# A change to a kernel

A Trainium2 kernel in raw Bass. Each change is traced through the code before it is run; then its result is given, and at the end why.

## The inputs

From the reference program:

~~~python
D_MODEL = 1024
BATCH = 1
SEQ = 128
DEPTH = 1
DEC_BATCH = 1
DEC_SEQ = 256
PAST_LEN = 128
GRID_W = 64
HEAD_DIM = 64
ATTN_HEADS = 8
KV_HEADS = 2
GQA_GROUP = ATTN_HEADS // KV_HEADS
ATTN_WIDTH = ATTN_HEADS * HEAD_DIM
KV_WIDTH = KV_HEADS * HEAD_DIM
ATTN_IN = ATTN_WIDTH + 2 * KV_WIDTH
ATTN_SCALE = HEAD_DIM ** -0.5
Q_BLOCK = 128
ROPE_THETA = 10000.0
ROPE_HALF = HEAD_DIM // 2
ROPE_FREQS = ROPE_HALF // 2
RWKV_HEAD = 64
RWKV_HEADS = 8
RWKV_WIDTH = RWKV_HEADS * RWKV_HEAD
DECAY_RANK = 64
ICLR_RANK = 64
GATE_RANK = 128
RWKV_SIZES = (RWKV_WIDTH, RWKV_WIDTH, RWKV_WIDTH, DECAY_RANK, DECAY_RANK, ICLR_RANK, ICLR_RANK, GATE_RANK)
RWKV_IN = 3 * RWKV_WIDTH + 2 * DECAY_RANK + 2 * ICLR_RANK + GATE_RANK
D_IN = ATTN_IN + RWKV_IN
MIX_WIDTH = ATTN_WIDTH + RWKV_WIDTH
DECAY_SCALE = 0.606531
GN_EPS = 64e-5
N_EXPERTS = 64
TOP_K = 6
N_GROUPS = 8
TOPK_GROUPS = 4
EXPERT_FF = 256
SHARED_FF = 256
ROUTED_SCALE = 2.5
EPS = 1e-6
f32 = jnp.float32
~~~

The reference program's inputs, by name, type and shape:

~~~text
x_prompt: float32 [1, 128, 1024]
x_sample: float32 [1, 256, 1024]
c: float32 [1, 1024]
cache_k: float32 [1, 1, 128, 2, 64]
cache_v: float32 [1, 1, 128, 2, 64]
state_rwkv: float32 [1, 1, 2, 8, 64, 64]
c_ctx: float32 [1024]
w_ada: float32 [1, 1024, 6144]
b_ada: float32 [1, 6144]
g_pre_mix: float32 [1, 1024]
g_post_mix: float32 [1, 1024]
g_pre_ffn: float32 [1, 1024]
g_post_ffn: float32 [1, 1024]
w_in: float32 [1, 1024, 2688]
w_out: float32 [1, 1024, 1024]
q_gain: float32 [1, 64]
k_gain: float32 [1, 64]
mu_prev: float32 [1, 1920]
mu_next: float32 [1, 1920]
decay_w0: float32 [1, 2, 512]
decay_w2: float32 [1, 2, 64, 512]
iclr_a0: float32 [1, 2, 512]
iclr_a2: float32 [1, 2, 64, 512]
gate_g2: float32 [1, 128, 512]
k_k: float32 [1, 512]
k_a: float32 [1, 512]
r_k: float32 [1, 8, 64]
lnx_g: float32 [1, 512]
lnx_b: float32 [1, 512]
router_w: float32 [1, 1024, 64]
router_b: float32 [1, 64]
expert_wg: float32 [1, 64, 1024, 256]
expert_wu: float32 [1, 64, 1024, 256]
expert_wd: float32 [1, 64, 256, 1024]
shared_wg: float32 [1, 1024, 256]
shared_wu: float32 [1, 1024, 256]
shared_wd: float32 [1, 256, 1024]
~~~

## The kernel

This version passes the check below. Parts that the changes do not touch are left out, as marked.

~~~python
from contextlib import ExitStack
import numpy as np
import concourse.bass as bass
from concourse import mybir
F32 = mybir.dt.float32
I32 = mybir.dt.int32
U32 = mybir.dt.uint32
ALU = mybir.AluOpType
ACT = mybir.ActivationFunctionType
AX = mybir.AxisListType
P = 128
D = 1024
KC = D // P
TT = 3
T = TT * P
NQ = 4
AIN = 768
NCH = 4
NZ = 15
DECAY_SCALE = 0.606531
GN_EPS = 64e-5
EPS = 1e-6
LEVELS = (2, 4, 8, 16, 32, 64)
E_N = 64
TOP_K = 6
ROUTED_SCALE = 2.5
FF = 256
BIG = 1 << 20
NB = E_N // 4
OVER = P * E_N
C_GPRE, C_QG, C_KG, C_MP, C_MN, C_W0, C_A0, C_KK, C_KA, C_RK = 0, 8, 9, 10, 25, 40, 48, 56, 60, 64
C_N = 68
CONSTS = [("ident", P), ("blk", P), ("nm0", P), ("nm1", P), ("st0", P), ("st1", P), ("in0", P),
          ("in1", P), ("ones", P), ("hm0", 384), ("hm1", 384), ("bones", 2), ("nscale", 1),
          ("nbias", 1), ("eps", 1), ("gneps", 1)]
EARLY = [("cos", T), ("sin", T), ("rot", P), ("dup0", P), ("dup1", P), ("hsum", 9 * 18), ("hbc", 9 * P)]
def offsets(parts):
    out, at = {}, 0
    for name, n in parts:
        out[name] = (at, n)
        at += n
    return out, at
OFF_C, N_C = offsets(CONSTS)
OFF_E, N_E = offsets(EARLY)
# ... lines 45 to 95 left out
Z_ORDER = [10, 11, 12, 13, 14, 5, 6, 7, 8, 9, 0, 1, 2, 3, 4]
CHUNKS = [(AIN + 10 * P, 5), (AIN + 5 * P, 5), (AIN, 5), (0, 6)]
I_DI, I_ATT, I_V, I_END = 15, 31, 36, 37
BLOCKS = ((0, 1, 2), (0, 2, 1))
def rep(ap, n):
    return ap.unsqueeze(1).to_broadcast([ap.shape[0], n, ap.shape[1]])
def wide(ap, n):
    return ap.unsqueeze(2).to_broadcast([ap.shape[0], ap.shape[1], n])
def program(nc, A, O):
    ctx = ExitStack()
    with ctx:
        def sb(name, cols, dt=F32, parts=P):
            return ctx.enter_context(nc.sbuf_tensor(name, [parts, cols], dt))
        names = {}
        def sem(name):
            if name not in names:
                names[name] = ctx.enter_context(nc.semaphore(name))
            return names[name]
        ps = ctx.enter_context(nc.psum_tensor("ps", [P, 8, 512], F32))
# ... lines 115 to 117 left out
        modrow = sb("modrow", 2 * 512)
        adarow = sb("adarow", 2 * 1024)
        small = sb("small", 685)
        arena = sb("arena", 43312)
        def cst(n):
            o, w = OFF_C[n]
            return const[:, o:o + w]
        def erl(n):
            o, w = OFF_E[n]
            return early[:, o:o + w]
        def ar(at, n):
            return arena[:, at:at + n]
        def sm(at, n=1):
            return small[:, at:at + n]
        w2d, w2a, g2 = (early[:, N_E + 512 * i:N_E + 512 * i + 512] for i in range(3))
        res = early[:, 0:3 * D].rearrange("p (t n) -> p t n", t=TT)
        R3, R4 = 21552, 33840
# ... lines 135 to 141 left out
        X = [ar(1024 * d, 1024).rearrange("p (u t) -> p u t", u=8) for d in range(2)]
        LT = [ar(2048 + 1024 * d, 1024).rearrange("p (u t) -> p u t", u=8) for d in range(2)]
        Y = [ar(4096 + 1024 * d, 1024).rearrange("p (u t) -> p u t", u=8) for d in range(2)]
        MT = [ar(6144 + 1024 * d, 1024).rearrange("p (u t) -> p u t", u=8) for d in range(2)]
        RB = [ar(8192 + 1024 * d, 1024).rearrange("p (u t) -> p u t", u=8) for d in range(2)]
        RK = [ar(10240 + 1024 * d, 1024).rearrange("p (u t) -> p u t", u=8) for d in range(2)]
# ... lines 148 to 157 left out
        Sp = [ar(19504 + 512 * d, 512).rearrange("p (j t) -> p j t", j=4) for d in range(2)]
        bktok = [ar(s, 1024).rearrange("p (a t) -> p a t", a=8) for s in (20528, 16944)]
        rwT = ar(18480, 1536).rearrange("p (a t) -> p a t", a=4)
        ring = [ar(R3 + 4096 * i, 4096).rearrange("p (c n) -> p c n", c=KC) for i in range(3)]
        aM, bM, kM, rM = (ar(R3 + 3072 * i, 3072).rearrange("p (a t) -> p a t", a=8) for i in range(4))
        xin = ar(R4, 3072).rearrange("p (t n) -> p t n", t=3)
        zs = ar(R4, 5760).rearrange("p (a t) -> p a t", a=NZ)
        SD = [ar(R4 + 512 * d, 512).rearrange("p (j t) -> p j t", j=4) for d in range(2)]
# ... lines 166 to 177 left out
        MB = ar(4096, 6144).rearrange("p (a s n) -> p a s n", a=3, s=2)
        h2 = ar(12336, 3072).rearrange("p (t n) -> p t n", t=3)
        h2T = ar(15408, 3072).rearrange("p (c t) -> p c t", c=KC)
        wtmp = ar(R4 + 4096, 512)
        csil = sm(0, 16).rearrange("p (c s) -> p c s", s=2)
        cvec = sm(16, 16)
        mcol = sm(32, 32).rearrange("p (a s c) -> p a s c", a=2, s=2)
        Acol = sm(64, 16).rearrange("p (s c) -> p s c", s=2)
        ss, rstd = sm(80, 3), sm(83, 3)
# ... lines 187 to 195 left out
        zero = sm(684).to_broadcast([P, P])
        mod_d = nc.dram_tensor("mod_scratch", [2, 6 * D], F32).ap()
        h2_d = nc.dram_tensor("h2_scratch", [T, D], F32).ap()
# ... lines 199 to 201 left out
        def s13(u):
            return slot13[u].rearrange("p (c n) -> p c n", c=KC)
        def sd(u):
            return slotd[u].rearrange("p (c n) -> p c n", c=2)
# ... lines 206 to 239 left out
        def gate(u):
            return ix[u][:, 2:3].bitcast(F32)
        yk_d = nc.dram_tensor("expert_rows", [T * TOP_K, D], F32).ap()
        list_d = nc.dram_tensor("slot_lists", [T * E_N, 4], I32).ap()
        def cc(at, n=1):
            return col[:, at:at + n]
        win = A["w_in"].rearrange("(p c) n -> p c n", c=KC)
        wada = A["w_ada"].rearrange("(p c) n -> p c n", c=KC)
        w_chunk = [ar(chunk_at[i], KC * P * n).rearrange("p (c n) -> p c n", c=KC)
                   for i, (_, n) in enumerate(CHUNKS)]
        def by(eng, out, in0, in1):
            return eng.tensor_tensor(out.rearrange("p (b t) -> p b t", b=3), in0.rearrange("p (b t) -> p b t", b=3),
                                     in1, ALU.mult)
        block = ctx.enter_context(nc.Block())
        @block.sync
        def _(sp):
            sp.dma_start(cvec, A["cvec"]).then_inc(sem("d_cvec"), 16)
            def ada(n):
                if n >= 3:
                    sp.wait_ge(sem("ada_ps"), n - 2)
                if n >= 2:
                    sp.wait_ge(sem("mod_ev"), n - 1)
                sp.dma_start(ring[n % 3], wada[:, :, n * 512:(n + 1) * 512]).then_inc(sem(f"d_ada{n % 3}"), 16)
                sp.dma_start(adarow[0:2, (n % 2) * 1024:(n % 2 + 1) * 1024],
                             A["adarows"][n, :].partition_broadcast(2)).then_inc(sem(f"d_ada{n % 3}"), 16)
            def chunk(i):
                c0, n = CHUNKS[i]
                sp.dma_start(w_chunk[i], win[:, :, c0:c0 + n * P]).then_inc(sem(f"d_win{i}"), 16)
            ada(0)
            ada(1)
            for t in range(TT):
                sp.dma_start(xin[:, t, :], A["x"][t * P:(t + 1) * P, :]).then_inc(sem("d_x"), 16)
            sp.dma_start(const[:, :], A["c_main"]).then_inc(sem("d_const"), 16)
            sp.dma_start(col[:, :], A["cols"]).then_inc(sem("d_const"), 16)
            for n in range(2, 8):
                ada(n)
            chunk(0)
            sp.dma_start(early[:, 0:N_E], A["c_early"]).then_inc(sem("d_early"), 16)
            sp.dma_start(w2d, A["decay_w2"]).then_inc(sem("d_early"), 16)
# ... lines 279 to 281 left out
            sp.dma_start(cv, A["cache_v"]).then_inc(sem("d_early"), 16)
            for i in range(1, 4):
                chunk(i)
            for n in range(8, 12):
                ada(n)
            sp.wait_ge(sem("kown"), 1)
            sp.dma_start(O["cache_k"], kown).then_inc(sem("d_out"), 16)
            sp.wait_ge(sem("z_act"), I_END)
            sp.dma_start(O["cache_v"], vown[:, 0, :]).then_inc(sem("d_out"), 16)
            sp.wait_ge(sem("zero"), 5)
            for d in range(2):
                for h in range(2):
# ... lines 294 to 298 left out
            for i, n in enumerate(("lnx_g", "lnx_b")):
                sp.dma_start(lnx[:, i, :], A[n].partition_broadcast(P)).then_inc(sem("d_lnx"), 16)
            for d in range(2):
                sp.wait_ge(sem("st_out"), d + 1)
# ... lines 303 to 308 left out
            sp.dma_start(woR, wo[:, 4:8, :]).then_inc(sem("d_wo"), 16)
            sp.wait_ge(sem("o_ps"), 6)
            sp.dma_start(woA, wo[:, 0:4, :]).then_inc(sem("d_wo"), 16)
            for a, sec in enumerate((2, 4, 3)):
                for s in range(2):
                    sp.dma_start(MB[:, a, s, :], mod_d[s, sec * D:(sec + 1) * D].partition_broadcast(P)
                                 ).then_inc(sem("d_mb"), 16)
# ... lines 316 to 323 left out
            sp.dma_start(rec.rearrange("p k w -> p (k w)"), A["c_rec"]).then_inc(sem("d_route"), 16)
            sp.dma_start(rbias, A["router_b"].partition_broadcast(P)).then_inc(sem("d_route"), 16)
            for t in range(TT):
                sp.wait_ge(sem("h2"), t + 1)
                sp.dma_start(h2_d[t * P:(t + 1) * P, :], h2[:, t, :]).then_inc(sem("d_h2"), 16)
            def load_expert(u, e, it):
                sp.dma_start(slot13[u], A["w13"][e]).then_inc(sem(f"d_we{u}"), 16)
                sp.dma_start(slotd[u], A["wd"][e]).then_inc(sem(f"d_we{u}"), 16)
# ... lines 332 to 349 left out
                        sp.wait_ge(sem("over"), (e + b * E_N + 1) * 11)
# ... lines 351 to 366 left out
        @block.gpsimd
        def _(pool):
            pool.memset(sm(684), 0.0).then_inc(sem("zero"), 1)
            def store_mod(n):
                pool.wait_ge(sem("mod_ev"), n + 1)
                pool.dma_start(mod_d[:, n * 512:(n + 1) * 512],
                               modrow[0:2, (n % 2) * 512:(n % 2 + 1) * 512]).then_inc(sem(f"mod_st{n % 2}"), 16)
            for n in range(4):
                store_mod(n)
            pool.wait_ge(sem("mod_st0"), 32)
            pool.wait_ge(sem("mod_st1"), 32)
            for a in range(2):
                for s in range(2):
                    pool.dma_start(mcol[:, a, s, :], mod_d[s, a * D:(a + 1) * D].rearrange("(p c) -> p c", c=KC)
                                   ).then_inc(sem("d_mcol"), 16)
            for n in range(4, 12):
                store_mod(n)
            pool.wait_ge(sem("ei"), 1)
            pool.wait_ge(sem("hb_ev"), 9)
            pool.wait_ge(sem("rope"), 6)
            for dj in range(8):
                ins = pool.tensor_tensor(bM[:, dj, :], aic[:, dj, :], kkb[:, dj % 4, :], ALU.mult)
            ins.then_inc(sem("zero"), 1)
            pool.wait_ge(sem("zero"), 2)
            for d in range(2):
                for j in range(4):
# ... lines 393 to 396 left out
                    ins = by(pool, rM[:, dj, :], zs[:, j, :], e[:, :, 1:P + 1] if d == 0 else iv[:, :, 0:P])
            ins.then_inc(sem("zero"), 1)
            pool.wait_ge(sem("prep"), 4)
            pool.wait_ge(sem("bon_ev"), 1)
            pool.wait_ge(sem("zero"), 3)
            for d in range(2):
                pool.memset(SD[d], 0.0).then_inc(sem("zero"), 1)
            pool.wait_ge(sem("mod_st0"), 96)
            pool.wait_ge(sem("mod_st1"), 96)
            pool.dma_start(list_d, A["c_list"]).then_inc(sem("d_list"), 16)
            pool.wait_ge(sem("sh_up"), 1)
            pool.tensor_tensor(hid[0], sgl[0], sgl[1], ALU.mult).then_inc(sem("sh_hid"), 1)
# ... lines 409 to 416 left out
            for b in range(4):
                pool.memset(xg[b], 0.0).then_inc(sem("zero"), 1)
            pool.wait_ge(sem("d_list"), 16 * (TT * TOP_K + 1))
            pool.dma_start(lists, list_d.rearrange("(b p e) w -> p b e w", b=3, p=P)).then_inc(sem("d_list"), 16)
            pool.wait_ge(sem("d_list"), 16 * (TT * TOP_K + 2))
            pool.wait_ge(sem("d_h2"), 48)
            pool.wait_ge(sem("zero"), 9)
            n_ix = sem("ix")
            last_token, last_row = pool.to_reg(T - 1), pool.to_reg(T * TOP_K - 1)
# ... lines 426 to 438 left out
            def rows(u, e, it, first):
                if not first:
                    pool.wait_ge(sem(f"d_sc{u}"), 16 * it)
                    pool.sem_inc(sem("go"), 1)
                pool.tensor_copy(ix[u], lists[:, 0, bass.ds(e, 1), :].rearrange("p e w -> p (e w)")).then_inc(n_ix, 1)
            def scatter(u, e):
                pool.wait_ge(sem("d_list"), 16 * (TT * TOP_K + 2))
                pool.wait_ge(n_ix, e * 2 + 4)
                pool.wait_ge(sem("yv"), e + 1)
                pool.wait_ge(sem("ya"), e + 1)
                pool.sem_inc(sem("go"), 1)
                pool.indirect_dma_start(out=yk_d, out_offset=bass.IndirectOffsetOnAxis(ap=ix[u][:, 0:1], axis=0),
                                        in_=yb[u % 2], in_offset=None, bounds_check=last_row,
                                        oob_is_err=False).then_inc(sem(f"d_sc{u}"), 16)
# ... lines 453 to 482 left out
                                         ).then_inc(sem("over"), 1)
                        pool.wait_ge(sem("d_h2"), 48)
                        pool.wait_ge(sem("over"), n * 11 + 1)
# ... lines 486 to 490 left out
                        pool.wait_ge(sem("over"), n * 11 + 10)
# ... lines 492 to 496 left out
                        pool.sem_inc(sem("over"), 1)
            pool.sem_inc(sem("scat"), 1)
        @block.scalar
        def _(act):
            n_own = [0]
            def own(ins):
                n_own[0] += 1
                ins.then_inc(sem("act_own"), 1)
                act.wait_ge(sem("act_own"), n_own[0])
            act.wait_ge(sem("d_cvec"), 16)
            act.activation(csil.rearrange("p c s -> p (c s)"), cvec, ACT.Silu).then_inc(sem("csil"), 1)
            act.wait_ge(sem("d_x"), 48)
            for t in range(TT):
                if t:
# ... lines 511 to 514 left out
            act.wait_ge(sem("d_const"), 32)
            act.activation(rstd, ss, ACT.Sqrt, scale=1.0 / D, bias=cst("eps")).then_inc(sem("rt"), 1)
            act.wait_ge(sem("acol"), 1)
            for t in range(TT):
                act.wait_ge(sem("xt_ps"), 2 * t + 2)
# ... lines 520 to 524 left out
            def z(i):
                act.wait_ge(sem("z_ps"), i + 1)
                b = ps[:, 2 + i % 6, 0:T]
                if i < I_DI:
                    j = Z_ORDER[i]
                    act.wait_ge(sem("c1"), 1)
                    ins = act.activation(zs[:, j, :], b, ACT.Copy, scale=c1[:, j:j + 1])
                elif i < I_ATT:
                    a, dj = divmod(i - I_DI, 8)
                    ins = act.activation((wdec, aic)[a][:, dj, :], b, ACT.Sigmoid, bias=cc((C_W0, C_A0)[a] + dj))
                elif i < I_V:
                    ins = act.activation(raw[:, i - I_ATT, :], b, ACT.Copy)
                else:
                    ins = act.activation(vown.rearrange("p a t -> p (a t)"), b, ACT.Copy)
                ins.then_inc(sem("z_act"), 1)
# ... lines 540 to 544 left out
            for i in range(10, I_ATT):
                z(i)
            act.wait_ge(sem("z_act"), I_ATT)
            act.activation(wdec.rearrange("p a t -> p (a t)"), wdec.rearrange("p a t -> p (a t)"), ACT.Exp,
                           scale=-DECAY_SCALE).then_inc(sem("decay"), 1)
# ... lines 550 to 559 left out
            act.activation(rs18, ps[0:18, 0, 0:T], ACT.Sqrt, scale=cst("nscale")[0:18, :],
                           bias=cst("nbias")[0:18, :]).then_inc(sem("nrm"), 1)
            act.wait_ge(sem("ko_ps"), 1)
            act.activation(kown, ps[:, 7, 0:P], ACT.Copy).then_inc(sem("kown"), 1)
# ... lines 564 to 671 left out
            def silu(u, e):
                act.wait_ge(sem("gu_ps"), e + 1)
                if not (isinstance(e, int) and e < 2):
                    act.wait_ge(sem("hid"), e - 1)
                act.activation(sgl[u % 2], ps[:, 2 + u % 2, 0:FF], ACT.Silu).then_inc(sem("sg"), 1)
            def tokens_t(u, e):
                act.wait_ge(sem("xt2"), e + 1)
                if not (isinstance(e, int) and e < 2):
                    act.wait_ge(sem("gu_ps"), e - 1)
                act.activation(xgT[u % 2][:, 4:8, :].rearrange("p c t -> p (c t)"), ps[:, 1, :], ACT.Copy
                               ).then_inc(sem("xta"), 1)
            def out_half(u, e, it):
                act.wait_ge(sem("dn_ps"), e + 1)
                act.wait_ge(sem("ix"), e * 2 + 4)
                if not (isinstance(e, int) and e < 2):
                    act.wait_ge(sem(f"d_sc{(u + 2) % 4}"), 16 * (it + (1 if u >= 2 else 0)))
                act.activation(yb[u % 2][:, 512:1024], ps[:, 6, :], ACT.Copy, scale=gate(u)).then_inc(sem("ya"), 1)
            def hidden_t(u, e):
                act.wait_ge(sem("at2"), e + 1)
                if not (isinstance(e, int) and e < 2):
                    act.wait_ge(sem("dn_ps"), e - 1)
                act.activation(hidT[u % 2].rearrange("p c t -> p (c t)"), ps[:, 4, 0:2 * P], ACT.Copy
                               ).then_inc(sem("hta"), 1)
            def expert(u, e, it, last=False):
                silu(u, e)
                if not last:
                    tokens_t((u + 1) % 4, e + 1)
                if not (isinstance(e, int) and e == 0):
                    out_half((u + 3) % 4, e - 1, it - (1 if u == 0 else 0))
                hidden_t(u, e)
# ... lines 702 to 712 left out
            with act.If(flag > 0):
                for b in range(2):
                    with act.Fori(0, E_N) as e:
                        n = e + b * E_N
                        act.wait_ge(sem("over"), n * 11 + 2)
                        act.activation(xgT[0].rearrange("p c t -> p (c t)"),
                                       ps[:, 0:2, :].rearrange("p a n -> p (a n)"), ACT.Copy).then_inc(sem("over"), 1)
                        act.wait_ge(sem("over"), n * 11 + 4)
                        act.activation(sgl[0], ps[:, 2, 0:FF], ACT.Silu).then_inc(sem("over"), 1)
                        act.wait_ge(sem("over"), n * 11 + 7)
                        act.activation(hidT[0].rearrange("p c t -> p (c t)"), ps[:, 4, 0:2 * P], ACT.Copy
                                       ).then_inc(sem("over"), 1)
                        act.wait_ge(sem("over"), n * 11 + 9)
                        act.activation(yb[0], ps[:, 5:7, :].rearrange("p a n -> p (a n)"), ACT.Copy, scale=gate(0)
                                       ).then_inc(sem("over"), 1)
# ... lines 728 to 735 left out
        def _(dve):
            n_own = [0]
            def own(ins):
                n_own[0] += 1
                ins.then_inc(sem("dve_own"), 1)
                dve.wait_ge(sem("dve_own"), n_own[0])
            told = {}
            def tell(ins, name):
                told[name] = told.get(name, 0) + 1
                ins.then_inc(sem(name), 1)
                dve.wait_ge(sem(name), told[name])
            def mod(n):
                sec = n // 2
                dve.wait_ge(sem("ada_ps"), n + 1)
                dve.wait_ge(sem(f"d_ada{n % 3}"), 32 * (n // 3 + 1))
                if n >= 2:
                    dve.wait_ge(sem(f"mod_st{n % 2}"), 16 * (n // 2))
                out = modrow[0:2, (n % 2) * 512:(n % 2 + 1) * 512]
                b = adarow[0:2, (n % 2) * 1024:(n % 2) * 1024 + 512]
                g = adarow[0:2, (n % 2) * 1024 + 512:(n % 2) * 1024 + 1024]
                if sec in (0, 1, 3):
                    tell(dve.tensor_tensor(out, ps[0:2, n % 2, :], b, ALU.add), "mod_ev")
                else:
                    own(dve.tensor_tensor(out, ps[0:2, n % 2, :], b, ALU.add))
                    tell(dve.scalar_tensor_tensor(out=out, in0=out, scalar=1.0 if sec == 4 else 0.0, in1=g,
                                                  op0=ALU.add, op1=ALU.mult), "mod_ev")
            mod(0)
            mod(1)
            dve.wait_ge(sem("rt"), 1)
            own(dve.reciprocal(rstd, rstd))
            for t in range(TT):
                tell(dve.tensor_scalar(xin[:, t, :], xin[:, t, :], rstd[:, t:t + 1], None, ALU.mult), "xn")
            own(dve.tensor_tensor(c1, cc(C_MP, 15), cc(C_MN, 15), ALU.add))
            tell(dve.tensor_scalar(c1, c1, -1.0, 1.0, ALU.mult, ALU.add), "c1")
            own(dve.tensor_scalar(ka1, cc(C_KA, 4), -1.0, 1.0, ALU.mult, ALU.add))
            for n in range(2, 8):
                mod(n)
            dve.wait_ge(sem("d_mcol"), 64)
            for s in range(2):
                ins = dve.scalar_tensor_tensor(out=Acol[:, s, :], in0=mcol[:, 1, s, :], scalar=1.0,
                                               in1=cc(C_GPRE, 8), op0=ALU.add, op1=ALU.mult)
            tell(ins, "acol")
            for t in range(TT):
                dve.wait_ge(sem("xt_ps"), 2 * t + 1)
# ... lines 780 to 784 left out
            def shift(i):
                j = Z_ORDER[i]
                b = ps[:, 2 + i % 6, :]
                dve.wait_ge(sem("z_act"), i + 1)
                for m, off in ((C_MP, -1), (C_MN, 1)):
                    for lo, hi in ((0, P), (P, T)):
                        a, e = (lo + 1, hi) if off < 0 else (lo, hi - 1)
                        ins = dve.scalar_tensor_tensor(out=zs[:, j, a:e], in0=b[:, a + off:e + off],
                                                       scalar=cc(m + j), in1=zs[:, j, a:e],
                                                       op0=ALU.mult, op1=ALU.add)
                        if (m, lo) == (C_MN, P):
                            tell(ins, "z_dve")
                        else:
                            own(ins)
            for i in range(15):
                shift(i)
            mod(8)
            mod(9)
            dve.wait_ge(sem("decay"), 1)
            dve.wait_ge(sem("zero"), 1)
            for d in range(2):
                for j in range(4):
# ... lines 807 to 816 left out
                    own(dve.tensor_copy(scS[:, 3 * dj:3 * dj + 3], first))
                    own(dve.tensor_copy(scE[:, 3 * dj:3 * dj + 3], last))
            dve.sem_inc(sem("ei"), 1)
            mod(10)
            mod(11)
            dve.wait_ge(sem("nrm"), 2)
            dve.reciprocal(rs18, rs18).then_inc(sem("nrm"), 1)
            for j in range(9):
# ... lines 825 to 844 left out
            def prep(j):
                for d in range(2):
                    dj = 4 * d + j
                    a, e, iv = aic[:, dj, :], Ebuf[:, dj], Ibuf[:, dj]
                    own(dve.tensor_scalar(tmp[d], a, cc(C_KA + j), ka1[:, j:j + 1], ALU.mult, ALU.add))
                    own(dve.tensor_tensor(tmp[d], tmp[d], zs[:, 4 + j, :], ALU.mult))
                    e0, i1 = e[:, :, 0:P], iv[:, :, 1:P + 1]
                    own(by(dve, kM[:, dj, :], tmp[d], i1 if d == 0 else e0))
                own(dve.tensor_tensor(tmp[0], tmp[0], tmp[1], ALU.add))
                tell(dve.scalar_tensor_tensor(out=zs[:, 4 + j, :], in0=tmp[0], scalar=cc(C_RK + j),
                                              in1=zs[:, j, :], op0=ALU.mult, op1=ALU.mult), "prep")
# ... lines 856 to 961 left out
            dve.wait_ge(sem("d_mb"), 144)
# ... lines 963 to 1030 left out
            own(dve.tensor_reduce(flagc[0:1, :], ps[0:1, 1, 0:P], AX.X, ALU.max))
            dve.tensor_scalar(flagi, flagc[0:1, :], float(OVER), None, ALU.is_ge).then_inc(sem("route"), 1)
            def hidden(u, e):
                dve.wait_ge(sem("sg"), e + 1)
                if not (isinstance(e, int) and e < 2):
                    dve.wait_ge(sem("at2"), e - 1)
                dve.tensor_tensor(hid[u % 2], sgl[u % 2], ps[:, 2 + u % 2, FF:2 * FF], ALU.mult
                                  ).then_inc(sem("hid"), 1)
            def tokens_t(u, e):
                dve.wait_ge(sem("xt2"), e + 1)
                if not (isinstance(e, int) and e < 2):
                    dve.wait_ge(sem("gu_ps"), e - 1)
                dve.tensor_copy(xgT[u % 2][:, 0:4, :].rearrange("p c t -> p (c t)"), ps[:, 0, :]
                                ).then_inc(sem("xtv"), 1)
            def out_half(u, e, it):
                dve.wait_ge(sem("dn_ps"), e + 1)
                dve.wait_ge(sem("ix"), e * 2 + 4)
                if not (isinstance(e, int) and e < 2):
                    dve.wait_ge(sem(f"d_sc{(u + 2) % 4}"), 16 * (it + (1 if u >= 2 else 0)))
                dve.tensor_scalar(yb[u % 2][:, 0:512], ps[:, 5, :], gate(u), None, ALU.mult).then_inc(sem("yv"), 1)
            def expert(u, e, it, last=False):
                hidden(u, e)
                if not last:
                    tokens_t((u + 1) % 4, e + 1)
                if not (isinstance(e, int) and e == 0):
                    out_half((u + 3) % 4, e - 1, it - (1 if u == 0 else 0))
# ... lines 1057 to 1072 left out
                        dve.wait_ge(sem("over"), n * 11 + 5)
                        dve.tensor_tensor(hid[0], sgl[0], ps[:, 2, FF:2 * FF], ALU.mult).then_inc(sem("over"), 1)
            def total(t):
                for k in range(TOP_K):
                    dve.wait_ge(sem(f"d_yk{t}{2 * k // TOP_K}"), 16)
                    ins = dve.tensor_tensor(ysh[:, t, :], ysh[:, t, :], yk[t][:, k * D:(k + 1) * D], ALU.add)
                    own(ins) if k < TOP_K - 1 else tell(ins, "moe")
            def final(t):
                s = min(t, 1)
                dve.wait_ge(sem("xrt"), TT + t + 1)
                own(dve.reciprocal(rx[:, t:t + 1], rx[:, t:t + 1]))
                own(dve.scalar_tensor_tensor(out=ysh[:, t, :], in0=ysh[:, t, :], scalar=rx[:, t:t + 1],
                                             in1=Gf[:, s, :], op0=ALU.mult, op1=ALU.mult))
                tell(dve.tensor_tensor(res[:, t, :], res[:, t, :], ysh[:, t, :], ALU.add), "fin")
# ... lines 1087 to 1094 left out
        def _(pe):
            ident = cst("ident")
            def mm(out, lhsT, rhs, start=True, stop=True):
                return pe.matmul(out, lhsT, rhs, start=start, stop=stop, skip_group_check=True)
            def tr(out, in_, n=P):
                return pe.transpose(out, in_, ident[0:n, 0:n])
            def ada(n):
                if n == 0:
                    pe.wait_ge(sem("csil"), 1)
                pe.wait_ge(sem(f"d_ada{n % 3}"), 32 * (n // 3 + 1))
                if n >= 2:
                    pe.wait_ge(sem("mod_ev"), n - 1)
                for c in range(KC):
                    ins = mm(ps[0:2, n % 2, :], csil[:, c, :], ring[n % 3][:, c, :], c == 0, c == KC - 1)
                ins.then_inc(sem("ada_ps"), 1)
            def z(i):
                b = ps[:, 2 + i % 6, :]
                if i >= 6:
                    pe.wait_ge(sem("z_act"), i - 5)
                    if i - 6 < NZ:
                        pe.wait_ge(sem("z_dve"), i - 5)
                if i < I_DI or I_ATT <= i < I_V:
                    if i < I_DI:
                        ch, n = divmod(i, 5)
                        if ch == 0:
                            n = i
                    else:
                        ch, n = 3, i - I_ATT
                    pe.wait_ge(sem(f"d_win{ch}"), 16)
                    for c in range(KC):
                        ins = mm(b[:, 0:T], w_chunk[ch][:, c, n * P:(n + 1) * P], hT[:, c, :], c == 0, c == KC - 1)
                elif i < I_ATT:
                    a, dj = divmod(i - I_DI, 8)
                    d, j = divmod(dj, 4)
                    pe.wait_ge(sem("d_early"), 96)
                    pe.wait_ge(sem("lowr"), 1)
                    r = slice(64 * d, 64 * d + 64)
                    ins = mm(b[:, 0:T], (w2d, w2a)[a][r, j * P:(j + 1) * P], zs[r, 12 + a, :])
                else:
                    for t in range(TT):
                        for c in range(KC):
                            ins = mm(b[:, t * P:(t + 1) * P], hT[:, c, t * P:(t + 1) * P],
                                     w_chunk[3][:, c, 5 * P:6 * P], c == 0, c == KC - 1)
                ins.then_inc(sem("z_ps"), 1)
            for n in range(8):
                ada(n)
            pe.wait_ge(sem("d_const"), 32)
            for t in range(TT):
                pe.wait_ge(sem("xn"), t + 1)
# ... lines 1144 to 1146 left out
                        k = 4 * hf + c
                        ins = tr(ps[:, 2 + 2 * t + hf, c * P:(c + 1) * P], xin[:, t, k:D:KC])
                    ins.then_inc(sem("xt_ps"), 1)
            pe.wait_ge(sem("ht_dve"), 3)
            pe.wait_ge(sem("ht_act"), 3)
            for i in range(I_ATT):
                z(i)
            ada(8)
            ada(9)
            for i in range(I_ATT, I_END):
                z(i)
            ada(10)
            ada(11)
            pe.wait_ge(sem("sq"), 9)
            pe.wait_ge(sem("mod_ev"), 12)
            hsum = erl("hsum").rearrange("p (j m) -> p j m", j=9)
            hbc = erl("hbc").rearrange("p (j m) -> p j m", j=9)
            for j in range(9):
# ... lines 1165 to 1168 left out
            for j in range(9):
                if j >= 6:
                    pe.wait_ge(sem("hb_ev"), j - 5)
                mm(ps[:, 2 + j % 6, 0:T], hbc[0:18, j, :], rs18).then_inc(sem("hb_ps"), 1)
            for j in range(5):
                pe.wait_ge(sem("hb_ev"), j + 1)
                if j >= 2:
                    pe.wait_ge(sem("rp_ev"), j - 1)
                mm(ps[:, j % 2, 0:T], erl("rot"), raw[:, j, :]).then_inc(sem("rp_ps"), 1)
            pe.wait_ge(sem("hb_ev"), 9)
            for t in range(TT):
# ... lines 1180 to 1183 left out
            tr(ps[:, 7, 0:P], raw[:, 4, 0:P])
            tr(ps[:, 7, P:2 * P], ck).then_inc(sem("ko_ps"), 1)
            pe.wait_ge(sem("rope"), 6)
            pe.wait_ge(sem("kown"), 2)
            for kv in range(2):
                mm(ps[:, 2 + kv, :], erl(f"dup{kv}"), kall).then_inc(sem("dup_ps"), 1)
            for t in range(TT):
                pe.wait_ge(sem("vt_ev"), t + 1)
                mm(ps[:, 4 + t, :], zs[:, 14, t * P:(t + 1) * P], g2).then_inc(sem("vt_ps"), 1)
            pe.wait_ge(sem("dup_ev"), 2)
            pe.wait_ge(sem("rp_ev"), 5)
# ... lines 1195 to 1226 left out
            pe.wait_ge(sem("prep"), 4)
            pe.wait_ge(sem("zero"), 3)
            pe.wait_ge(sem("at_ev"), 6)
            for p in range(3):
# ... lines 1231 to 1299 left out
                    pe.wait_ge(sem("sp"), 2)
# ... lines 1301 to 1346 left out
            def project(t, half):
                src, w = ((attnT, woA), (rwT, woR))[half]
                for hf in range(2):
                    for c in range(4):
                        ins = mm(ps[:, 2 * t + hf, :], src[:, c, t * P:(t + 1) * P],
                                 w[:, c, hf * 512:(hf + 1) * 512], half == 0 and c == 0, half == 1 and c == 3)
                return ins
# ... lines 1354 to 1363 left out
            def logits(t):
                pe.wait_ge(sem("ht2_ev"), 2 * t + 2)
                for c in range(KC):
                    ins = mm(ps[:, 0, t * E_N:(t + 1) * E_N], h2T[:, c, t * P:(t + 1) * P], rwv[:, c, :],
                             c == 0, c == KC - 1)
                return ins
            def transposed(t):
                pe.wait_ge(sem("h2"), t + 1)
                for hf in range(2):
                    if t:
                        pe.wait_ge(sem("ht2_ev"), 2 * (t - 1) + hf + 1)
                    for c in range(4):
                        ins = tr(ps[:, 6 + hf, c * P:(c + 1) * P], h2[:, t, 4 * hf + c:D:KC])
                    ins.then_inc(sem("ht2_ps"), 1)
            def up(bank, xT, w, name):
                for c in range(KC):
                    ins = mm(ps[:, bank, :], xT[:, c, :], w[:, c, :], c == 0, c == KC - 1)
                ins.then_inc(sem(name), 1)
            def hid_t(bank, h, name):
                for c in range(2):
                    ins = tr(ps[:, bank, c * P:(c + 1) * P], h[:, c:FF:2])
                ins.then_inc(sem(name), 1)
            def down(bank, hT_, w, name):
                for hf in range(2):
                    for c in range(2):
                        ins = mm(ps[:, bank + hf, :], hT_[:, c, :], w[:, c, hf * 512:(hf + 1) * 512], c == 0, c == 1)
                ins.then_inc(sem(name), 1)
            def positions():
                pe.wait_ge(sem("route"), 3)
                for t in range(TT):
                    b = ps[:, 1, t * E_N:(t + 1) * E_N]
                    ins = mm(b, cst("st0"), emask[:, t, :], True, t == 0)
                    for s in range(t):
                        ins = mm(b, cst("ones"), emask[:, s, :], False, s == t - 1)
                ins.then_inc(sem("route"), 1)
# ... lines 1399 to 1424 left out
            pe.wait_ge(sem("route"), 6)
            tr(ps[0:1, 1, 0:P], flagc).then_inc(sem("route"), 1)
            pe.wait_ge(sem("route"), 8)
            pe.wait_ge(sem("sh_y"), TT)
            def tokens_t(u, e, it):
                pe.wait_ge(sem(f"d_xg{u}"), 16 * (it + 1))
                if not (isinstance(e, int) and e == 0):
                    pe.wait_ge(sem("xtv"), e)
                    pe.wait_ge(sem("xta"), e)
                for c in range(KC):
                    ins = tr(ps[:, c // 4, (c % 4) * P:(c % 4 + 1) * P], xg[u][:, c:D:KC])
                ins.then_inc(sem("xt2"), 1)
# ... lines 1437 to 1449 left out
            def finish(u, e, it):
                pe.wait_ge(sem("hta"), e + 1)
                if not (isinstance(e, int) and e == 0):
                    pe.wait_ge(sem("yv"), e)
                    pe.wait_ge(sem("ya"), e)
                down(5, hidT[u % 2], sd(u), "dn_ps")
# ... lines 1456 to 1475 left out
                        ins.then_inc(sem("over"), 1)
                        pe.wait_ge(sem("over"), n * 11 + 3)
                        pe.wait_ge(sem("d_ov"), (n + 1) * 32)
                        up(2, xgT[0], s13(0), "over")
                        pe.wait_ge(sem("over"), n * 11 + 6)
                        hid_t(4, hid[0], "over")
                        pe.wait_ge(sem("over"), n * 11 + 8)
                        down(5, hidT[0], sd(0), "over")
def host_layout(inputs):
    f = {k: np.ascontiguousarray(np.asarray(v)) for k, v in inputs.items()}
    main, early = constant_arrays()
    def tiles(v, n):
        return v.reshape(n, P).T
# ... lines 1489 to 1496 left out
        tiles(f["k_k"][0], 4), tiles(f["k_a"][0], 4), tiles(f["r_k"][0], 4)], 1)
    zero = np.zeros(D, np.float32)
    gains = np.stack([zero, zero, f["g_post_mix"][0], zero, f["g_pre_ffn"][0], f["g_post_ffn"][0]])
    a["adarows"] = np.stack([f["b_ada"][0].reshape(12, 512), gains.reshape(12, 512)], 1).reshape(12, 1024)
    a["w_ada"], a["w_in"], a["w_out"] = f["w_ada"][0], f["w_in"][0], f["w_out"][0]
    a["decay_w2"] = f["decay_w2"][0].reshape(P, 512)
    a["iclr_a2"] = f["iclr_a2"][0].reshape(P, 512)
    a["gate_g2"] = f["gate_g2"][0]
# ... lines 1505 to 1514 left out
    a["c_iota"] = np.tile(np.arange(E_N, dtype=np.float32), (P, 1))
# ... lines 1516 to 1520 left out
    a["c_list"] = np.tile(np.array([BIG, BIG, 0, 0], np.int32), (T * E_N, 1))
    return {k: np.ascontiguousarray(v) for k, v in a.items()}
OUTS = [("y", (T, D)), ("cache_k", (P, P)), ("cache_v", (P, P)), ("state", (2, 2, 64, 4, 64))]
def kernel(**inputs):
# ... lines 1525 to 1527 left out
    arrays, ins, outs = {}, {}, {}
    for name, a in host_layout(inputs).items():
        arrays[f"in_{name}"] = a
        ins[name] = nc.dram_tensor(f"in_{name}", a.shape, mybir.dt.from_np(a.dtype), kind="ExternalInput").ap()
    for name, shape in OUTS:
        outs[name] = nc.dram_tensor(f"out_{name}", shape, F32, kind="ExternalOutput").ap()
# ... lines 1534 to 1540 left out
~~~

## The check

Each version is built for the chip and then run in the instruction-level simulator with its race detector on. The run must end, and the outputs must be finite and agree with the reference within bounds. A version can fail by a data race, a semaphore race, a deadlock, NaN or inf, wrong values, a read of memory that it has not written, or a refusal by the build. The simulator fills memory that was never written with NaN and refuses most reads of bytes that still belong to an earlier tile.

## Change 1, to the kernel above

~~~diff
--- before.py
+++ after.py
@@ -158,7 +158,10 @@
         Sp = [ar(19504 + 512 * d, 512).rearrange("p (j t) -> p j t", j=4) for d in range(2)]
         bktok = [ar(s, 1024).rearrange("p (a t) -> p a t", a=8) for s in (20528, 16944)]
         rwT = ar(18480, 1536).rearrange("p (a t) -> p a t", a=4)
-        ring = [ar(R3 + 4096 * i, 4096).rearrange("p (c n) -> p c n", c=KC) for i in range(3)]
+        NRING = 6
+        ring = [ar(R3 + 2048 * i, 2048) for i in range(NRING)]
+        mod_a, ada_a = ar(R4 + 3072, 512), ar(R4 + 3584, 512)
+        plus = sm(0)
         aM, bM, kM, rM = (ar(R3 + 3072 * i, 3072).rearrange("p (a t) -> p a t", a=8) for i in range(4))
         xin = ar(R4, 3072).rearrange("p (t n) -> p t n", t=3)
         zs = ar(R4, 5760).rearrange("p (a t) -> p a t", a=NZ)
@@ -179,8 +182,8 @@
         h2 = ar(12336, 3072).rearrange("p (t n) -> p t n", t=3)
         h2T = ar(15408, 3072).rearrange("p (c t) -> p c t", c=KC)
         wtmp = ar(R4 + 4096, 512)
-        csil = sm(0, 16).rearrange("p (c s) -> p c s", s=2)
-        cvec = sm(16, 16)
+        csil = sm(300, 256).rearrange("p (c m) -> p c m", m=32)
+        cvec = sm(16, 16).rearrange("p (c s) -> p c s", s=2)
         mcol = sm(32, 32).rearrange("p (a s c) -> p a s c", a=2, s=2)
         Acol = sm(64, 16).rearrange("p (s c) -> p s c", s=2)
         ss, rstd = sm(80, 3), sm(83, 3)
@@ -244,7 +247,6 @@
         def cc(at, n=1):
             return col[:, at:at + n]
         win = A["w_in"].rearrange("(p c) n -> p c n", c=KC)
-        wada = A["w_ada"].rearrange("(p c) n -> p c n", c=KC)
         w_chunk = [ar(chunk_at[i], KC * P * n).rearrange("p (c n) -> p c n", c=KC)
                    for i, (_, n) in enumerate(CHUNKS)]
         def by(eng, out, in0, in1):
@@ -253,26 +255,23 @@
         block = ctx.enter_context(nc.Block())
         @block.sync
         def _(sp):
-            sp.dma_start(cvec, A["cvec"]).then_inc(sem("d_cvec"), 16)
-            def ada(n):
-                if n >= 3:
-                    sp.wait_ge(sem("ada_ps"), n - 2)
-                if n >= 2:
-                    sp.wait_ge(sem("mod_ev"), n - 1)
-                sp.dma_start(ring[n % 3], wada[:, :, n * 512:(n + 1) * 512]).then_inc(sem(f"d_ada{n % 3}"), 16)
-                sp.dma_start(adarow[0:2, (n % 2) * 1024:(n % 2 + 1) * 1024],
-                             A["adarows"][n, :].partition_broadcast(2)).then_inc(sem(f"d_ada{n % 3}"), 16)
+            sp.dma_start(sm(16, 16), A["cvec"]).then_inc(sem("d_cvec"), 16)
+            def ada(k):
+                if k >= NRING:
+                    sp.wait_ge(sem("ada_in"), k - NRING + 1)
+                sp.dma_start(ring[k % NRING], A["w_ada"][k]).then_inc(sem(f"d_ada{k % NRING}"), 16)
             def chunk(i):
                 c0, n = CHUNKS[i]
                 sp.dma_start(w_chunk[i], win[:, :, c0:c0 + n * P]).then_inc(sem(f"d_win{i}"), 16)
-            ada(0)
-            ada(1)
             for t in range(TT):
                 sp.dma_start(xin[:, t, :], A["x"][t * P:(t + 1) * P, :]).then_inc(sem("d_x"), 16)
+            for k in range(3):
+                ada(k)
             sp.dma_start(const[:, :], A["c_main"]).then_inc(sem("d_const"), 16)
             sp.dma_start(col[:, :], A["cols"]).then_inc(sem("d_const"), 16)
-            for n in range(2, 8):
-                ada(n)
+            sp.dma_start(ada_a, A["ada_a"]).then_inc(sem("d_rows"), 16)
+            for k in range(3, KC):
+                ada(k)
             chunk(0)
             sp.dma_start(early[:, 0:N_E], A["c_early"]).then_inc(sem("d_early"), 16)
             sp.dma_start(w2d, A["decay_w2"]).then_inc(sem("d_early"), 16)
@@ -282,8 +281,11 @@
             sp.dma_start(cv, A["cache_v"]).then_inc(sem("d_early"), 16)
             for i in range(1, 4):
                 chunk(i)
-            for n in range(8, 12):
-                ada(n)
+            for g in range(2):
+                sp.dma_start(adarow[:, g * 1024:(g + 1) * 1024], A["adarows"][g]).then_inc(sem("d_rows"), 16)
+            sp.dma_start(plus, A["ada_plus"]).then_inc(sem("d_rows"), 16)
+            for k in range(KC, 3 * KC):
+                ada(k)
             sp.wait_ge(sem("kown"), 1)
             sp.dma_start(O["cache_k"], kown).then_inc(sem("d_out"), 16)
             sp.wait_ge(sem("z_act"), I_END)
@@ -367,20 +369,15 @@
         @block.gpsimd
         def _(pool):
             pool.memset(sm(684), 0.0).then_inc(sem("zero"), 1)
-            def store_mod(n):
-                pool.wait_ge(sem("mod_ev"), n + 1)
-                pool.dma_start(mod_d[:, n * 512:(n + 1) * 512],
-                               modrow[0:2, (n % 2) * 512:(n % 2 + 1) * 512]).then_inc(sem(f"mod_st{n % 2}"), 16)
-            for n in range(4):
-                store_mod(n)
-            pool.wait_ge(sem("mod_st0"), 32)
-            pool.wait_ge(sem("mod_st1"), 32)
-            for a in range(2):
-                for s in range(2):
-                    pool.dma_start(mcol[:, a, s, :], mod_d[s, a * D:(a + 1) * D].rearrange("(p c) -> p c", c=KC)
-                                   ).then_inc(sem("d_mcol"), 16)
-            for n in range(4, 12):
-                store_mod(n)
+            pool.memset(csil.rearrange("p c m -> p (c m)"), 0.0).then_inc(sem("csil"), 1)
+            def store_mod(g):
+                pool.wait_ge(sem("mod_ev"), g)
+                for i in range(4):
+                    n = 4 * g + i
+                    pool.dma_start(mod_d[:, n * 512:(n + 1) * 512],
+                                   modrow[32 * i:32 * i + 2, (g - 1) * 512:g * 512]).then_inc(sem("mod_st"), 16)
+            store_mod(1)
+            store_mod(2)
             pool.wait_ge(sem("ei"), 1)
             pool.wait_ge(sem("hb_ev"), 9)
             pool.wait_ge(sem("rope"), 6)
@@ -401,8 +398,7 @@
             pool.wait_ge(sem("zero"), 3)
             for d in range(2):
                 pool.memset(SD[d], 0.0).then_inc(sem("zero"), 1)
-            pool.wait_ge(sem("mod_st0"), 96)
-            pool.wait_ge(sem("mod_st1"), 96)
+            pool.wait_ge(sem("mod_st"), 128)
             pool.dma_start(list_d, A["c_list"]).then_inc(sem("d_list"), 16)
             pool.wait_ge(sem("sh_up"), 1)
             pool.tensor_tensor(hid[0], sgl[0], sgl[1], ALU.mult).then_inc(sem("sh_hid"), 1)
@@ -504,7 +500,8 @@
                 ins.then_inc(sem("act_own"), 1)
                 act.wait_ge(sem("act_own"), n_own[0])
             act.wait_ge(sem("d_cvec"), 16)
-            act.activation(csil.rearrange("p c s -> p (c s)"), cvec, ACT.Silu).then_inc(sem("csil"), 1)
+            act.wait_ge(sem("csil"), 1)
+            act.activation(csil[:, :, 0:2], cvec, ACT.Silu).then_inc(sem("csil"), 1)
             act.wait_ge(sem("d_x"), 48)
             for t in range(TT):
                 if t:
@@ -744,23 +741,17 @@
                 told[name] = told.get(name, 0) + 1
                 ins.then_inc(sem(name), 1)
                 dve.wait_ge(sem(name), told[name])
-            def mod(n):
-                sec = n // 2
-                dve.wait_ge(sem("ada_ps"), n + 1)
-                dve.wait_ge(sem(f"d_ada{n % 3}"), 32 * (n // 3 + 1))
-                if n >= 2:
-                    dve.wait_ge(sem(f"mod_st{n % 2}"), 16 * (n // 2))
-                out = modrow[0:2, (n % 2) * 512:(n % 2 + 1) * 512]
-                b = adarow[0:2, (n % 2) * 1024:(n % 2) * 1024 + 512]
-                g = adarow[0:2, (n % 2) * 1024 + 512:(n % 2) * 1024 + 1024]
-                if sec in (0, 1, 3):
-                    tell(dve.tensor_tensor(out, ps[0:2, n % 2, :], b, ALU.add), "mod_ev")
+            def mod(g):
+                dve.wait_ge(sem("ada_in"), KC * (g + 1))
+                out = modrow[:, (g - 1) * 512:g * 512]
+                b = adarow[:, (g - 1) * 1024:(g - 1) * 1024 + 512]
+                m = adarow[:, (g - 1) * 1024 + 512:g * 1024]
+                if g == 1:
+                    own(dve.tensor_tensor(out, ps[:, 0, :], b, ALU.add))
                 else:
-                    own(dve.tensor_tensor(out, ps[0:2, n % 2, :], b, ALU.add))
-                    tell(dve.scalar_tensor_tensor(out=out, in0=out, scalar=1.0 if sec == 4 else 0.0, in1=g,
-                                                  op0=ALU.add, op1=ALU.mult), "mod_ev")
-            mod(0)
-            mod(1)
+                    own(dve.scalar_tensor_tensor(out=out, in0=ps[:, 1, :], scalar=plus, in1=b, op0=ALU.add,
+                                                 op1=ALU.add))
+                tell(dve.tensor_tensor(out, out, m, ALU.mult), "mod_ev")
             dve.wait_ge(sem("rt"), 1)
             own(dve.reciprocal(rstd, rstd))
             for t in range(TT):
@@ -768,12 +759,16 @@
             own(dve.tensor_tensor(c1, cc(C_MP, 15), cc(C_MN, 15), ALU.add))
             tell(dve.tensor_scalar(c1, c1, -1.0, 1.0, ALU.mult, ALU.add), "c1")
             own(dve.tensor_scalar(ka1, cc(C_KA, 4), -1.0, 1.0, ALU.mult, ALU.add))
-            for n in range(2, 8):
-                mod(n)
-            dve.wait_ge(sem("d_mcol"), 64)
+            dve.wait_ge(sem("d_rows"), 64)
+            dve.wait_ge(sem("ada_in"), KC)
+            tell(dve.tensor_tensor(mod_a, ps[:, 0, :], ada_a, ALU.add), "moda")
+            dve.wait_ge(sem("modt"), 1)
+            mt = ps[:, 1, :].rearrange("p (k a h r) -> p r a h k", k=4, a=2, h=2)
+            g4 = cc(C_GPRE, 8).rearrange("p (h k) -> p h k", h=2)
             for s in range(2):
-                ins = dve.scalar_tensor_tensor(out=Acol[:, s, :], in0=mcol[:, 1, s, :], scalar=1.0,
-                                               in1=cc(C_GPRE, 8), op0=ALU.add, op1=ALU.mult)
+                dve.tensor_copy(mcol[:, 0, s, :].rearrange("p (h k) -> p h k", h=2), mt[:, s, 0])
+                ins = dve.scalar_tensor_tensor(out=Acol[:, s, :].rearrange("p (h k) -> p h k", h=2), in0=mt[:, s, 1],
+                                               scalar=1.0, in1=g4, op0=ALU.add, op1=ALU.mult)
             tell(ins, "acol")
             for t in range(TT):
                 dve.wait_ge(sem("xt_ps"), 2 * t + 1)
@@ -798,8 +793,8 @@
                             own(ins)
             for i in range(15):
                 shift(i)
-            mod(8)
-            mod(9)
+                if i == 12:
+                    mod(1)
             dve.wait_ge(sem("decay"), 1)
             dve.wait_ge(sem("zero"), 1)
             for d in range(2):
@@ -817,8 +812,7 @@
                     own(dve.tensor_copy(scS[:, 3 * dj:3 * dj + 3], first))
                     own(dve.tensor_copy(scE[:, 3 * dj:3 * dj + 3], last))
             dve.sem_inc(sem("ei"), 1)
-            mod(10)
-            mod(11)
+            mod(2)
             dve.wait_ge(sem("nrm"), 2)
             dve.reciprocal(rs18, rs18).then_inc(sem("nrm"), 1)
             for j in range(9):
@@ -1098,15 +1092,20 @@
                 return pe.matmul(out, lhsT, rhs, start=start, stop=stop, skip_group_check=True)
             def tr(out, in_, n=P):
                 return pe.transpose(out, in_, ident[0:n, 0:n])
-            def ada(n):
-                if n == 0:
-                    pe.wait_ge(sem("csil"), 1)
-                pe.wait_ge(sem(f"d_ada{n % 3}"), 32 * (n // 3 + 1))
-                if n >= 2:
-                    pe.wait_ge(sem("mod_ev"), n - 1)
-                for c in range(KC):
-                    ins = mm(ps[0:2, n % 2, :], csil[:, c, :], ring[n % 3][:, c, :], c == 0, c == KC - 1)
-                ins.then_inc(sem("ada_ps"), 1)
+            def ada(k):
+                g, c = divmod(k, KC)
+                if k == 0:
+                    pe.wait_ge(sem("csil"), 2)
+                pe.wait_ge(sem(f"d_ada{k % NRING}"), 16 * (k // NRING + 1))
+                if k == KC:
+                    pe.wait_ge(sem("moda"), 1)
+                if k == 2 * KC:
+                    pe.wait_ge(sem("acol"), 1)
+                bank = (0, 0, 1)[g]
+                for i in range(4):
+                    ins = mm(ps[32 * i:32 * i + 32, bank, :], csil[:, c, :], ring[k % NRING][:, i * 512:(i + 1) * 512],
+                             c == 0, c == KC - 1)
+                ins.then_inc(sem("ada_in"), 1)
             def z(i):
                 b = ps[:, 2 + i % 6, :]
                 if i >= 6:
@@ -1136,8 +1135,8 @@
                             ins = mm(b[:, t * P:(t + 1) * P], hT[:, c, t * P:(t + 1) * P],
                                      w_chunk[3][:, c, 5 * P:6 * P], c == 0, c == KC - 1)
                 ins.then_inc(sem("z_ps"), 1)
-            for n in range(8):
-                ada(n)
+            for k in range(KC):
+                ada(k)
             pe.wait_ge(sem("d_const"), 32)
             for t in range(TT):
                 pe.wait_ge(sem("xn"), t + 1)
@@ -1147,18 +1146,23 @@
                         k = 4 * hf + c
                         ins = tr(ps[:, 2 + 2 * t + hf, c * P:(c + 1) * P], xin[:, t, k:D:KC])
                     ins.then_inc(sem("xt_ps"), 1)
+            pe.wait_ge(sem("moda"), 1)
+            for k in range(4):
+                ins = tr(ps[:, 1, k * P:(k + 1) * P], mod_a[:, k * P:(k + 1) * P])
+            ins.then_inc(sem("modt"), 1)
             pe.wait_ge(sem("ht_dve"), 3)
             pe.wait_ge(sem("ht_act"), 3)
             for i in range(I_ATT):
                 z(i)
-            ada(8)
-            ada(9)
+                if 3 <= i < 11:
+                    ada(KC + i - 3)
             for i in range(I_ATT, I_END):
                 z(i)
-            ada(10)
-            ada(11)
+                ada(2 * KC + i - I_ATT)
+            ada(3 * KC - 2)
+            ada(3 * KC - 1)
             pe.wait_ge(sem("sq"), 9)
-            pe.wait_ge(sem("mod_ev"), 12)
+            pe.wait_ge(sem("mod_ev"), 2)
             hsum = erl("hsum").rearrange("p (j m) -> p j m", j=9)
             hbc = erl("hbc").rearrange("p (j m) -> p j m", j=9)
             for j in range(9):
@@ -1497,8 +1501,19 @@
         tiles(f["k_k"][0], 4), tiles(f["k_a"][0], 4), tiles(f["r_k"][0], 4)], 1)
     zero = np.zeros(D, np.float32)
     gains = np.stack([zero, zero, f["g_post_mix"][0], zero, f["g_pre_ffn"][0], f["g_post_ffn"][0]])
-    a["adarows"] = np.stack([f["b_ada"][0].reshape(12, 512), gains.reshape(12, 512)], 1).reshape(12, 1024)
-    a["w_ada"], a["w_in"], a["w_out"] = f["w_ada"][0], f["w_in"][0], f["w_out"][0]
+    one = np.ones(D, np.float32)
+    gains = np.stack([zero, zero, f["g_post_mix"][0], one, f["g_pre_ffn"][0], f["g_post_ffn"][0]])
+    def quarters(v):
+        return np.repeat(v.reshape(-1, 4, 1, 512), 32, 2).reshape(-1, P, 512)
+    def by_column(v):
+        return v.reshape(-1, 2, P, 2, 4).transpose(0, 1, 3, 4, 2).reshape(v.shape)
+    bias = f["b_ada"][0].reshape(3, 2 * D)
+    a["ada_a"] = quarters(by_column(bias[0:1]))[0]
+    a["adarows"] = np.concatenate([quarters(bias[1:]), quarters(gains.reshape(3, 2 * D)[1:])], 2)
+    a["ada_plus"] = (np.arange(P) < 64).astype(np.float32)[:, None]
+    wa = f["w_ada"][0].reshape(P, KC, 3, 2 * D).transpose(2, 1, 0, 3).copy()
+    wa[0] = by_column(wa[0].reshape(-1, 2 * D)).reshape(wa[0].shape)
+    a["w_ada"], a["w_in"], a["w_out"] = wa.reshape(3 * KC, P, 2 * D), f["w_in"][0], f["w_out"][0]
     a["decay_w2"] = f["decay_w2"][0].reshape(P, 512)
     a["iclr_a2"] = f["iclr_a2"][0].reshape(P, 512)
     a["gate_g2"] = f["gate_g2"][0]
~~~

### Trace

1. The diff in order.
- `ring` becomes six 2048-column slots at R3. `mod_a`, `ada_a` are new at R4+3072 and R4+3584, and `plus` is `sm(0)`.
- `csil` moves to `sm(300, 256)` as 8 x 32 columns; `cvec` gets a 3-D view.
- SP: `ada(k)` loads 24 slabs; new `d_rows` loads; two-row broadcasts go.
- Pool: memsets `csil`; `store_mod(g)` sends quarter rows to `mod_d`; `mcol` reload goes; `mod_st` replaces `mod_st0` and `mod_st1`.
- ACT: Silu into `csil[:, :, 0:2]`.
- DVE: `mod(1)`, `mod(2)`, `mod_a`, and `mcol`/`Acol` from PSUM bank 1.
- PE: column-tiled `ada(k)`, four transposes into bank 1, interleaving with `z`.
- Host: new weight, bias and gain layouts.

2. Space. Six slots of 2048 end at 21552+12288 = 33840 = R4, the old ring's end. `mod_a` is 36912..37424 and `ada_a` 37424..37936; `xin` ends at 36912. No overlap there. The `zs` view starts at R4 with 384 columns per row, so `mod_a` shares rows 8 and 9, and `ada_a` shares 9 and 10. Can `zs` be written too early? The first ACT write is `Z_ORDER[0]` = 10 and needs `z_ps` 1. PE reaches `z(0)` after waiting `moda`, which follows DVE's read of `ada_a`. The transposes of `mod_a` precede `z` on PE, and the Trainium skill (TensorE) says MATMULs complete in program order. Closed.

3. `csil` contents. Pool runs `pool.memset(csil..., 0.0).then_inc(sem("csil"), 1)`; ACT waits `csil` 1, writes columns 0 and 1 of each c, and raises it to 2; PE waits 2 at k = 0. Each count has one meaning. The names in `small` at 300..556 are in left-out lines, so sharing there cannot be settled.

4. Ring counts. k = 0..5 load free; k = 6 waits `ada_in` 1, k = 7 waits 2, k = 8 waits 3, k = 23 waits 18. Slot 0 holds k = 0, 6, 12, 18, for which PE waits 16, 32, 48, 64. Each reload follows PE's use of the previous slab, so two loads never share a semaphore in flight. The increment sits on the last of four matmuls and covers the others by PE order.

5. Matmul legality. `lhsT` is 128 x 32, the moving operand 128 x 512, the outputs `ps[32 * i:32 * i + 32, bank, :]`. Do four open groups in one bank clear each other's bits? The PSUM page of the Trainium skill makes the clear cover the bank times the quadrants written, and groups in different quadrants independent. Output starts 0, 32, 64, 96 are column tiles. Operand widths fit one bank. Closed.

6. Banks 0 and 1. g = 0 fills bank 0; DVE waits `ada_in` 8, reads it and tells `moda`. PE transposes into bank 1 after `moda`, signalling `modt`. DVE reads bank 1 and tells `acol`. g = 1 writes bank 0 only after `moda`; g = 2 writes bank 1 only after `acol`. The hsum work that reuses bank 0 waits `mod_ev` 2, after both reads. `z` uses banks 2..7. No same-bank overlap appears.

7. Cycles. DVE's `d_rows` 64 needs four loads: `ada_a`, two `adarow`, `plus`. SP's printed waits before the last are only `ada_in` 1 and 2, met by PE without DVE. DVE finishes `xn` before waiting `d_rows`, so PE gets past the x transposes.
`mod(1)` follows `shift(12)` and waits `ada_in` 16. PE issues ada(8) after z(3) and ada(15) after z(10); z(10) needs `z_dve` 5, already given. z(18) needs `z_dve` 13, told before `mod(1)`.
From z(31), ada(16)..ada(21) are issued, then 22 and 23; `mod(2)` waits 24 after `ei`. z(36) needs `z_act` 31. Pool sits in `store_mod(2)` until then and owes DVE only `zero` 1, given at the start. No cycle.

8. Values. Transposed column k*128+m holds `mod_a[m, k*128+p]` with m = 64a+32h+r. `by_column` turns (a, p, h, k) into (a, h, k, p), so `mt[:, s, a]` gives source column 1024a+8p+4h+k, matching the old `"(p c)"` load with c = 4h+k. `g4` splits c alike. The weight rows reshape to (p, c), matching `csil[:, c, :]`.
For g = 1 the gains are `g_post_mix` and `one`; for g = 2 `plus` is 1 below partition 64, exactly section 4, then gains for 4 and 5. Stores use n = 4g+i: 4..7 and 8..11. Values agree with the old formulas.

9. Operands. `mt` and `ps[:, 1, :]` are each the sole PSUM input; the other input is SBUF. `modrow` and `adarow` have 128 partitions by `sb`'s default, and all the new DVE operands start at partition 0. `plus` is [P, 1]. Pool touches SBUF only.

10. Removed waits. `mod_d` sections 0 and 1 are no longer written. The printed reads ask for sections 2, 4, 3. The old DVE waited `mod_st{n%2}` up to 80 at `mod(10)` and `mod(11)`, proving stores 0..9 landed before later DVE work. Those waits are gone. Reuse of `modrow` is safe because g = 1 and g = 2 use separate halves. Is SP's `mod_d` read still ordered? What remains is Pool's `pool.wait_ge(sem("mod_st"), 128)`, for all eight stores, followed by the `d_list` DMA. Before the change, stores 10 and 11 had only the corresponding Pool wait among the printed lines, so a reader of section 5 would need a wait downstream of it. SP's lines just before and after the MB loads are left out, so whether such a wait also precedes MB is not visible. This remains open, not a finding.

11. Earlier loads. `chunk(0)` formerly followed `mod_ev` 6 and now follows only `ada_in` 2. Its addresses and ACT's squaring scratch are in left-out lines, so a clash is neither shown nor excluded. `early` is a separate tensor. Later ring uses such as `bM` wait `hb_ev` 9, after all `ada` work on PE.

12. Weighing. Counts, layouts, banks and waits close on the printed lines. The riskiest access is SP's MB read of `mod_d` without DVE's old `mod_st` waits; the only printed guard is Pool's `mod_st` 128 ahead of `d_list`. If SP lacks a wait behind it, the first failure would be a data race. With no failure shown, the forecast is a pass, with that reservation.

Verdict before the run: it passes the check (chance of passing: 66 in 100).

### Result

The version failed with a data race.

~~~text
RaceCondition: Single-core race (core 0)
READ(mod_scratch) without proper synchronization with prior op WRITE(mod_scratch) that updates mod_st to 16, but this READ only waited on mod_st >= 0. Both are SDMA packets (numbered per (queue, engine) ring, over the whole run, in the order their producers registered them): prior is packets on SWDGE queue 0 (qPoolDynamic) engines 0,1,2,3,4,5,6,7,8,9,10,11,12,13,14,15 (#0 on engine 0); current is packets on HWDGE queue of SP (qSPDynamicHW) engines 0,1,2,3,4,5,6,7,8,9,10,11,12,13,14,15 (#61 on engine 0): different DMA queues, and nothing but a waited semaphore orders packets across queues. Reme [cut]
Prior Instruction I-319 :  PL DMACopy wait:S[mod_ev]>=1 out=[dt.float32@mod_scratch_set+2048:[[6144, 2], [1, 512]]] in=[dt.float32@modrow_set:[[1024, 2], [1, 512]]] queue=qPoolDynamic mode=Copy oob_is_err=True cce_op=AluOpType.bypass single_packet=False ant_dge_precooked=False  update:S[mod_st]+=16
Current Instruction I-140 :  SP DMACopy out=[dt.float32@arena_set+4096:[[43312, 128], [1, 1024]]] in=[dt.float32@mod_scratch_set+2048:[[0, 128], [1, 1024]]] queue=qSPDynamicHW mode=Copy oob_is_err=True cce_op=AluOpType.bypass single_packet=False ant_dge_precooked=True  update:S[d_mb]+=16
~~~

## Trying a fix

The prior write is I-319, Pool's store at element 2048 of mod_scratch, raising mod_st to 16. The current read is I-140, SP's load of section 2 (2 * D = 2048) into MB at arena 4096, which knows only mod_st >= 0; the message is cut at "Reme". Before the change, DVE's mod(6) to mod(11) waited for stores 4 to 9, which cover sections 2, 3 and 4, so SP likely inherited that order through DVE's later signals. The new mod(g) dropped those waits, as step 10 noted but left open. Pool's own wait for mod_st 128 does not reach this read. SP needs the full count: eight stores of 16 make 128, since a part count identifies no store. Waiting just before the MB loop covers every section, including any later SP read of section 5, without delaying DVE.

~~~diff
--- before.py
+++ after.py
@@ -312,4 +312,5 @@
             sp.wait_ge(sem("o_ps"), 6)
             sp.dma_start(woA, wo[:, 0:4, :]).then_inc(sem("d_wo"), 16)
+            sp.wait_ge(sem("mod_st"), 128)
             for a, sec in enumerate((2, 4, 3)):
                 for s in range(2):
~~~

The count 128 is reached only when all eight stores have landed, and nothing increments mod_st afterwards, so the reads of sections 2, 4 and 3 are ordered. The stores need only mod_ev 1 and 2, which precede the PE work that raises o_ps to 6, so no cycle arises. The remaining risk is a second fault, such as sharing in small at 300 to 556, whose other names are in left-out lines. Chance of passing: 85 in 100.

The patched version passed the check.

The run confirms that the wait removes the race, and the check found no second fault behind it; it was not made on a chip. The patch cures the fault. The `MB` loads now also wait for stores 10 and 11, which hold section 5, but the one count that these eight stores share, with none waiting for another, cannot tell them apart. The fix's "without delaying DVE" holds only for DVE's work ahead of `dve.wait_ge(sem("d_mb"), 144)`: that wait comes behind the `MB` loads, so the work after it can still wait on the stores. The whole change is kept. The increments of `o_ps` are in left-out lines, but the printed `ko_ps` and `kown` already carried the old order from PE's wait on `mod_ev` 12 to SP.

## Why change 1 failed

A DMA that reads what another DMA wrote is ordered behind it by a wait on the writer's full count, on its own engine or inherited through a chain of waits. The Trainium skill (DMA) says so: placement on a queue does not order the two.

Before the change, the chain's printed links were DVE's waits up to 80, then `pe.wait_ge(sem("mod_ev"), 12)`, then `ko_ps` to ACT and `kown` to SP. Now `mod_ev` 2 says only that `modrow` is computed. SP's `sp.wait_ge(sem("zero"), 5)` does not help, since Pool makes those increments before its `mod_st` wait.

A chip could read stale rows, though the stores are issued well ahead; not run.

The trace in hindsight. Step 10 reached the place and stopped. It noted that the removed waits covered stores 0 to 9 and quoted the remaining Pool wait, then wrote "This remains open, not a finding", and step 12 turned that into a pass. It took stores 10 and 11 as the case to compare, although the printed reads need exactly stores 4 to 9, which the old DVE waits covered. Its reason for leaving the matter open is also false in part: it says that SP's lines just before the `MB` loads are left out, but the `woR` load, `sp.wait_ge(sem("o_ps"), 6)` and the `woA` load are printed there, and the gap before them is lines 303 to 308. No untouched left-out line could wait on `mod_st` itself, since the change introduces that name.

The loss could be found in the printed code: `pe.wait_ge(sem("mod_ev"), 12)` became `pe.wait_ge(sem("mod_ev"), 2)`, the new `mod(g)` has no `mod_st` wait, and the only printed wait on `mod_st` sits on Pool, followed by the list DMA and later work. The counts in steps 4 and 7 hold on recount, and the patched version passed with that one wait added.

To carry over. When a change removes an engine's wait on a DMA store's semaphore, list every reader of the stored DRAM and check that each still has a wait downstream of the full count, including readers on other engines that relied on the removed wait through a third semaphore.
